# A change to a kernel

A Trainium2 kernel in raw Bass. Each change is traced through the code before it is run; then its result is given, and at the end why.

## The inputs

From the reference program:

~~~python
D_MODEL = 1024
BATCH = 1
SEQ = 256
DEPTH = 1
D_MIX = D_MODEL
CONV_CH = D_MIX // 2
CONV_WIDTH = 31
FOX_HEADS = 8
FOX_HEAD_DIM = 64
FOX_WIDTH = FOX_HEADS * FOX_HEAD_DIM
Q_BLOCK = 128
N_MEM = 256
MEM_HEADS = 4
MEM_HEAD_DIM = 128
MEM_INNER = MEM_HEADS * MEM_HEAD_DIM
D_FF = 4 * D_MODEL
EPS = 1e-6
NEG_INF = -1e30
IN_COLS = 2 * CONV_CH + 3 * FOX_WIDTH + FOX_HEADS
N_META = 16
D_MIX_2 = 2 * D_MODEL
SSD_HEAD_DIM = 64
SSD_HEADS = 24
D_SSD = SSD_HEADS * SSD_HEAD_DIM
SSD_GROUPS = 4
SSD_STATE = 128
SSD_CONV = 4
SSD_CHUNK = 128
D_XBC = D_SSD + 2 * SSD_GROUPS * SSD_STATE
D_SC = D_MIX_2 - D_SSD
SC_CONV = 3
D_IN = D_SSD + D_XBC + SSD_HEADS + 3 * D_SC
PEER_HEADS = 8
PEER_KEYS = 128
PEER_EXPERTS = PEER_KEYS * PEER_KEYS
PEER_TOPK = 16
PEER_QDIM = 256
PEER_HALF = PEER_QDIM // 2
PEER_BLOCK = 512
_drawn_inputs = setup_inputs
def setup_inputs(seed=0):
    out = dict(first_inputs(seed))
    for name, value in second_inputs(seed + 1).items():
        if name != "x":
            out[name + "_2"] = value
    return out
def setup_inputs(seed=0):
    import zlib
    import numpy as np
    out = dict(_drawn_inputs(seed))
    spreads = {}
    factors = {'conv_ln_b': 3.039, 'conv_ssd_b_2': 4.47, 'd_skip_2': 4.028, 'g_ffn_2': 3.04}
    for name, (base, spread) in spreads.items():
        noise = np.random.default_rng([zlib.crc32(name.encode()), seed]).standard_normal(out[name].shape)
        drawn = base * np.exp(spread * noise) if base else spread * noise
        out[name] = __import__('jax').numpy.asarray(drawn.astype(out[name].dtype))
    for name, factor in factors.items():
        out[name] = (out[name] * factor).astype(out[name].dtype)
    return out
~~~

## The kernel

This version passes the check below. Parts that the changes do not touch are left out, as marked.

~~~python
from contextlib import ExitStack
import numpy as np
import concourse.bass as bass
from concourse import mybir
P = 128
F32 = mybir.dt.float32
F32R = mybir.dt.float32r
U32 = mybir.dt.uint32
BF16 = mybir.dt.bfloat16
ACT = mybir.ActivationFunctionType
ALU = mybir.AluOpType
AX_X = mybir.AxisListType.X
D = 1024
KT = D // P
T = 256
TT = T // P
EPS = 1e-6
NEG = -1e30
SLOTS = 4
BLK = 1024
# ... lines 21 to 34 left out
PEER_H, TOPK, KEYS = 8, 16, 128
HK = PEER_H * TOPK
# ... lines 37 to 96 left out
class Steps:
# ... lines 98 to 103 left out
    def wait(self, n=None):
        self.eng.wait_ge(self.sem, self.n if n is None else n)
def build(nc, stream, gain_cols, cols, rows, post_gains, x, mem, meta, keys_in, out, h2_spill):
    ctx = ExitStack()
    with ctx:
# ... lines 109 to 115 left out
        wh = sb("wh", [P, SLOTS, BLK], F32R)
        wl = sb("wl", [P, SLOTS, BLK], F32R)
# ... lines 118 to 121 left out
        xh, xl = xhl[:, :, 0, :], xhl[:, :, 1, :]
# ... lines 123 to 208 left out
        eqs = at("eqs", [P, 2, TOPK, HK], 81920, BF16)
# ... lines 210 to 213 left out
        BV = at("BV", [P, TT, PEER_H, TOPK], 101376)
# ... lines 215 to 219 left out
        NAT = at("NAT", [P, TT, 3, HK], 111616)
        gsum = at("gsum", [P, 2, TT * PEER_H], 114688)
# ... lines 222 to 231 left out
        AO = ps("AO", [P, 2, 512])
# ... lines 233 to 239 left out
        w_used = sem("w_used")
# ... lines 241 to 252 left out
        tile_rstd, tile_scaled = sem("tile_rstd"), sem("tile_scaled")
# ... lines 254 to 256 left out
        tile_turned, tile_hi, tile_lo = sem("tile_turned"), sem("tile_hi"), sem("tile_lo")
# ... lines 258 to 288 left out
        top_sub, top_exp, top_nat, top_turn, top_T = (sem(n) for n in (
# ... lines 290 to 321 left out
        NORMS = (0, 2, 3, 4, 5)
        HALVES = (slice(0, D // 2), slice(D // 2, D))
# ... lines 324 to 362 left out
        def _(sp):
# ... lines 364 to 367 left out
            sp.dma_start(colp[:, :], cols).then_inc(par_in, 16)
# ... lines 369 to 418 left out
        def _(act):
            step = Steps(act, act_step)
            act.dma_start(gain[:, :], gain_cols).then_inc(gain_in, 16)
            def split(b0, j, i=0):
# ... lines 423 to 425 left out
                if not (type(i) is int and 4 * i + b < 4):
                    act.wait_ge(w_used, i * 4 + (b - 3))
                nc.scalar.copy(wh[:, s, :], raw[:, s, :]).then_inc(split_hi, 1)
# ... lines 429 to 461 left out
            def tile_high(n):
                for i in range(KT):
                    act.wait_ge(tile_turned, KT * NORMS.index(n) + i + 1)
                    nc.scalar.activation(xh[:, i, token_cols(n)], turn_bank(n, i)[:, 0:T], ACT.Copy,
                                         scale=gain[:, n * KT + i:n * KT + i + 1]).then_inc(tile_hi, 1)
# ... lines 467 to 480 left out
            def evac(name, j, dest, n=T, scale=1.0, i=0, func=ACT.Copy):
                e = A_BASE[name] + j
                act.wait_ge(w_used, i * 4 + (STREAM[name] + j + 1))
# ... lines 484 to 517 left out
            def fox_picks(h):
                nc.scalar.activation(FV[:, h:h + FOX_H // 2, :], row_pick[:, LO_ROW + FOX_H + h:LO_ROW + FOX_H + h + FOX_H // 2]
                                     [:, :, None].to_broadcast([P, FOX_H // 2, T]), ACT.Copy).then_inc(picked, 1)
            for j in range(8):
# ... lines 522 to 527 left out
                if j == 2:
                    act.wait_ge(f_z, 2)
                    step(nc.scalar.activation(stat[:, 32:48], stat[:, 32:48], ACT.Exp))
                    step.wait()
# ... lines 532 to 541 left out
            act.wait_ge(w_used, LAST["v"])
# ... lines 543 to 566 left out
            for s in range(8):
# ... lines 568 to 571 left out
                if s == 7:
                    values_high(s - 2)
                    act.wait_ge(w_used, LAST["mv"])
# ... lines 575 to 600 left out
            def post(p):
# ... lines 602 to 615 left out
                act.wait_ge(w_used, LAST[STAGE_BEFORE[p + 2]])
# ... lines 617 to 651 left out
            def mlp(name, n, hid, act_, ah, base):
                b0 = STREAM[name]
                def hidden(s, i):
                    b = b0 if type(i) is int and i + s == 0 else b0 + 2 * s - 1
                    act.wait_ge(w_used, i * 4 + (b + 1))
# ... lines 657 to 696 left out
            step.wait()
# ... lines 698 to 719 left out
            for j in range(12):
# ... lines 721 to 729 left out
                act.wait_ge(w_used, STREAM["z"] + 4 * g + 4)
                nc.scalar.activation(Z[:, :, 512 * g:512 * g + 512],
                                     Y[:, g % 2, :].rearrange("p (j c) -> p j c", j=TT), ACT.Silu).then_inc(z_out, 1)
            def sc_out(n):
                act.wait_ge(w_used, STREAM["sc"] + n + 1)
# ... lines 735 to 802 left out
            def hidden(c, b, s, i=0):
                act.wait_ge(w_used, i * 4 + (b + 1))
# ... lines 805 to 810 left out
            nc.scalar.activation(BV[:, :, :, :], BV[:, :, :, :], ACT.Exp).then_inc(top_exp, 1)
# ... lines 812 to 856 left out
            def both(c, s, i, first):
# ... lines 858 to 861 left out
                if type(c) is int and c == PAIRED - 1:
                    act.wait_ge(w_used, TAIL - 2)
# ... lines 864 to 890 left out
            def second(c, s, i, slot):
                if not (type(c) is int and c == 0):
                    act.wait_ge(w_used, c + (TAIL - 1))
# ... lines 894 to 915 left out
            nc.scalar.activation(fin_j[:, 0, :], fin_t[:, 0, :], ACT.Square, scale=D ** -0.5,
# ... lines 917 to 919 left out
            for m, h in enumerate(HALVES):
                act.wait_ge(fin_y, 2 + 2 * m)
                nc.scalar.activation(fin_j[:, 1, h], fin_t[:, 1, h], ACT.Square, scale=D ** -0.5,
# ... lines 923 to 926 left out
            for k in range(TT):
                act.wait_ge(fin_rstd, k + 1)
                act.wait_ge(fin_y, 3 + 2 * k)
                nc.scalar.activation(fin_x[:, k, HALVES[1]], fin_w[:, k, :], ACT.Copy,
                                     scale=stat[:, 12 + k:13 + k]).then_inc(fin_act, 1)
        @block.vector
        def _(dve):
            step = Steps(dve, vec_step)
            def split(b0, j, i=0):
# ... lines 936 to 938 left out
                nc.vector.tensor_tensor(wl[:, s, :], raw[:, s, :], wh[:, s, :].bitcast(F32), ALU.subtract)\
# ... lines 940 to 942 left out
                    split(b0 + 4, j)
            def mem_part(g):
                dve.wait_ge(norm_hi, g + 1)
                for i in range(2):
                    kt = 2 * g + i
                    ins = nc.vector.scalar_tensor_tensor(
                        out=ml[:, kt, :], in0=M[:, g % 2, T * i:T * i + T], scalar=gain[:, KT + kt:KT + kt + 1],
                        in1=mh[:, kt, :].bitcast(F32), op0=ALU.mult, op1=ALU.subtract)
# ... lines 951 to 956 stand in the diff
                inverse(8 + k, tile_rstd)
                if n and k == 0:
# ... lines 959 to 965 stand in the diff
                for i in range(KT):
                    dve.wait_ge(tile_hi, KT * NORMS.index(n) + i + 1)
                    nc.vector.scalar_tensor_tensor(
                        out=xl[:, i, token_cols(n)], in0=turn_bank(n, i)[:, 0:T],
                        scalar=gain[:, n * KT + i:n * KT + i + 1],
                        in1=xh[:, i, token_cols(n)].bitcast(F32), op0=ALU.mult, op1=ALU.subtract).then_inc(tile_lo, 1)
            def norm(n):
                tile_scale(n, 0)
# ... lines 974 to 979 left out
            def meta_low():
                dve.wait_ge(meta_hi, 1)
                for i in range(KT):
                    ins = nc.vector.scalar_tensor_tensor(
                        out=xl[:, i, 0:META], in0=meta_bank(i), scalar=gain[:, 4 * KT + i:4 * KT + i + 1],
                        in1=xh[:, i, 0:META].bitcast(F32), op0=ALU.mult, op1=ALU.subtract)
# ... lines 986 to 995 left out
            nc.vector.tensor_reduce(at_row, ident[:, :].rearrange("p (g r) -> p r g", r=ROWS_OF)[:, 0:LO_ROW + FOX_H, :],
                                    AX_X, ALU.add).then_inc(picked, 1)
            dve.wait_ge(picked, 1)
            nc.vector.tensor_reduce(row_pick[:, LO_ROW + 2 * FOX_H:GROUP_AT], at_row[:, LO_ROW:], AX_X, ALU.add)\
                .then_inc(picked, 1)
            nc.vector.tensor_tensor(row_pick[:, LO_ROW + FOX_H:LO_ROW + 2 * FOX_H], at_row[:, 0:FOX_H],
                                    at_row[:, LO_ROW:], ALU.add).then_inc(picked, 1)
            nc.vector.tensor_reduce(row_pick[:, GROUP_AT:GROUP_AT + SSD_G],
                                    ident[:, :].rearrange("p (g r) -> p g r", r=ROWS_OF), AX_X, ALU.add)\
# ... lines 1005 to 1021 left out
            def conv(k):
# ... lines 1023 to 1032 left out
                nc.vector.scalar_tensor_tensor(out=CV[:, c, :], in0=src,
                                               scalar=col("conv_w", c * CONV_W + w), in1=CV[:, c, :],
                                               op0=ALU.mult, op1=ALU.add).then_inc(conv_step, 1)
# ... lines 1036 to 1048 left out
            def forget(part):
                z8 = stat[:, 32:48].rearrange("p (j h) -> p j h", j=TT)
                zf = SQ[:, 0, 0:16].rearrange("p (j h) -> p j h", j=TT)
                if part == 0:
# ... lines 1053 to 1055 left out
                    step(nc.vector.tensor_tensor(zf, Y[:, 1, 0:16].rearrange("p (j h) -> p j h", j=TT),
                                                 bf[:, None, :].to_broadcast([P, TT, FOX_H]), ALU.add))
                    step.wait()
# ... lines 1059 to 1127 left out
            nc.vector.scalar_tensor_tensor(out=CV[:, :, :], in0=AO[:, 0, 0:T][:, None, :].to_broadcast([P, CT, T]),
                                           scalar=-1.0 / CONV_CH, in1=CV[:, :, :], op0=ALU.mult,
                                           op1=ALU.add).then_inc(ln_xc, 1)
# ... lines 1131 to 1134 left out
            nc.vector.tensor_scalar(v, AO[:, 1, 0:T], 1.0 / CONV_CH, EPS, ALU.mult, ALU.add).then_inc(ln_var, 1)
            dve.wait_ge(ln_rstd, 1)
            step(nc.vector.reciprocal(v, v))
            step.wait()
# ... lines 1139 to 1147 left out
            def post(p):
                def weighed_rows(k, h):
                    nc.vector.tensor_tensor(xn[:, k, h], Y[:, k, h], rowg[:, p, h], ALU.mult).then_inc(post_y, 1)
                def add_rows(k, h):
                    nc.vector.scalar_tensor_tensor(out=X[:, k, h], in0=xn[:, k, h], scalar=stat[:, 12 + k:13 + k],
                                                   in1=X[:, k, h], op0=ALU.mult, op1=ALU.add).then_inc(x_ready, 1)
# ... lines 1154 to 1204 left out
            def mlp(name, n, hid, act_, ah, al, func, free_base, base):
                b0 = STREAM[name]
                def hidden(c, s, i):
                    dve.wait_ge(hid_part, i * 2 + (base + s + 1))
                    nc.vector.tensor_tensor(hid[:, s, :], AO[:, s, 0:T], hid[:, s, :], ALU.add).then_inc(a_free, 1)
# ... lines 1210 to 1253 left out
            step.wait()
# ... lines 1255 to 1264 left out
            step.wait()
# ... lines 1266 to 1277 left out
            def conv4(i):
                for w in range(4):
                    for j in range(4):
# ... lines 1281 to 1284 left out
                        if w == 0:
                            bias = colp[:, bass.ds(i * 4 + (COL["ssd_b"] + j), 1)]
                            nc.vector.tensor_scalar(dst, src, wt, bias, ALU.mult, ALU.add).then_inc(xconv, 1)
                        else:
                            dve.wait_ge(xconv, i * 16 + (4 * w + j - 3))
                            nc.vector.scalar_tensor_tensor(out=dst, in0=src, scalar=wt, in1=dst,
                                                           op0=ALU.mult, op1=ALU.add).then_inc(xconv, 1)
# ... lines 1292 to 1322 left out
            def add_state(g, decayed):
                dve.wait_ge(st_prod, SSD_G + g + 1)
                step.wait(decayed)
                nc.vector.tensor_tensor(ST[:, GW * g:GW * g + GW], ST[:, GW * g:GW * g + GW],
                                        M[:, g % 2, 0:GW], ALU.add).then_inc(st_done, 1)
            def sc_split(n):
                split(STREAM["sc"] + 4, n)
            def sc_taps(k):
# ... lines 1331 to 1335 left out
                for w in range(3):
# ... lines 1337 to 1341 left out
                    else:
                        nc.vector.scalar_tensor_tensor(out=dst, in0=src, scalar=wt, in1=dst, op0=ALU.mult,
                                                       op1=ALU.add).then_inc(sc_u, 1)
# ... lines 1345 to 1361 left out
            def masked(c):
                dve.wait_ge(cb_prod, c + 1)
                nc.vector.tensor_tensor(CBM[:, :, :], M[:, 0, :].rearrange("p (g l) -> p g l", g=SSD_G),
                                        upper[:, None, :].to_broadcast([P, SSD_G, P]), ALU.mult).then_inc(cb_mask, 1)
# ... lines 1366 to 1393 left out
            for k in range(16):
# ... lines 1395 to 1422 left out
                if k in SC_TAPS_AT:
                    sc_taps(SC_TAPS_AT.index(k))
# ... lines 1425 to 1449 left out
            nc.vector.tensor_tensor(X[:, 0, :], X[:, 0, :], Y[:, 0, :], ALU.add).then_inc(x_ready, 1)
            for m, h in enumerate(HALVES):
                if m == 0:
                    dve.wait_ge(half_rows, 4)
                else:
                    dve.wait_ge(w_used, LAST["wout2"])
                nc.vector.tensor_tensor(X[:, 1, h], X[:, 1, h], Y[:, 1, h], ALU.add).then_inc(x_ready, 1)
# ... lines 1457 to 1460 left out
            def find_second(hs, seen):
                step.wait(seen)
# ... lines 1463 to 1465 left out
            for j in range(17):
# ... lines 1467 to 1473 left out
                if hs >= 0:
                    step.wait(first)
# ... lines 1476 to 1481 left out
                if hs >= 0:
                    step.wait(swapped)
# ... lines 1484 to 1487 left out
            def turn(ins, us):
                n = step(ins)
                turns[0] += us
                while turns[0] >= SPLIT_EVERY and turns[1] < FIRST_TURN:
                    split(P0 + 4, turns[1])
                    turns[0] -= SPLIT_EVERY
                    turns[1] += 1
                return n
            step.wait()
            V = V16[:, :, :, :].rearrange("p j (h s) k -> p j h s k", s=2)
            for j in range(TT):
                turn(nc.vector.tensor_copy(I16B[:, j, :, :, :].rearrange("p s a h -> p h s a"),
                                           I16[:, j, :, :].rearrange("p (h s) a -> p h s a", s=2)), 0.35)
            for j in range(TT):
                for a0, a1, w, o in ROWS:
                    n = a1 - a0
                    turn(nc.vector.tensor_tensor(
                        cand[:, j, :, o:o + n * w].rearrange("p h (a b) -> p h a b", a=n),
                        V[:, j, :, 0, a0:a1][:, :, :, None].to_broadcast([P, PEER_H, n, w]),
                        V[:, j, :, 1, 0:w][:, :, None, :].to_broadcast([P, PEER_H, n, w]), ALU.add), 0.2)
            best = [(cand[:, j, h, :], BR[:, j, h, :], PU[:, j, h, :]) for j in range(TT) for h in range(PEER_H)]
            for half in (slice(0, 8), slice(8, 16)):
                step.wait()
                for vals, top, pos in best:
                    turn(nc.vector.max(top[:, half], vals), 0.14)
                step.wait()
                for vals, top, pos in best:
                    turn(nc.vector.max_index(pos[:, half], top[:, half], vals), 0.27)
                if half.start == 0:
                    for vals, top, pos in best:
                        turn(nc.vector.match_replace(vals, top[:, half], vals, 3 * NEG), 0.27)
            BRV, BVV = (t[:, :, :, :].rearrange("p j h k -> p (j h) k") for t in (BR, BV))
            nc.vector.tensor_tensor(BVV, BRV, BRV[:, :, 0:1].to_broadcast([P, TT * PEER_H, TOPK]), ALU.subtract)\
                .then_inc(top_sub, 1)
            step.wait()
            pu = PU[:, :, :, :].rearrange("p j h k -> p j (h k)")
            turn(nc.vector.tensor_scalar(PD[:, 0, :, :], pu, 4, None, ALU.logical_shift_right), 0.29)
            turn(nc.vector.tensor_scalar(PD[:, 1, :, :], pu, 15, 16, ALU.bitwise_and, ALU.bitwise_or), 0.29)
            step.wait()
            turn(nc.vector.tensor_tensor(PD[:, 2, :, :], PD[:, 1, :, :], PD[:, 0, :, :], ALU.logical_shift_left), 0.45)
            step.wait()
            turn(nc.vector.tensor_scalar(PA[:, 0, :, :], PD[:, 2, :, :], 4, None, ALU.logical_shift_right), 0.29)
            turn(nc.vector.tensor_scalar(PD[:, 3, :, :], PD[:, 2, :, :], 15, None, ALU.bitwise_and), 0.29)
            step.wait()
            turn(nc.vector.tensor_tensor(PA[:, 1, :, :], PD[:, 3, :, :], PD[:, 0, :, :], ALU.logical_shift_right), 0.45)
            step.wait()
            turn(nc.vector.tensor_copy(PF[:, :, :, :].rearrange("p n j (k h) -> p (n j) k h", h=PEER_H),
                                       PA[:, :, :, :].rearrange("p n j (h k) -> p (n j) k h", h=PEER_H)), 0.5)
            dve.wait_ge(indexed, 2)
            for j in range(TT):
                if j:
                    dve.wait_ge(top_exp, 1)
# ... lines 1540 to 1545 stand in the diff
                                                 PF[:, half, j, :][:, None, :].to_broadcast([P, TOPK, HK]),
                                                 ranks[:, 1 - half:TOPK + 1 - half, :], ALU.is_equal), 1.25)
                step.wait()
                for half in range(2):
                    e = eqs[:, half, :, :].rearrange("p a (k h) -> p a k h", h=PEER_H)
# ... lines 1551 to 1568 stand in the diff
            dve.wait_ge(top_T, TT)
            def one_hots(c):
                s = c % 2
                if c >= 2:
                    dve.wait_ge(g_prod, c - 1)
                nc.vector.tensor_tensor(found[:, s, :, :, :], numbers[:, None, :, :].to_broadcast([P, 2 * RUNS, KEYS, PAIR]),
                                        picks[:, c, 0:2 * RUNS, None, :].to_broadcast([P, 2 * RUNS, KEYS, PAIR]), ALU.is_equal)\
                    .then_inc(hot2, 1)
                if c == 0:
                    parts_of_weights()
                dve.wait_ge(hot2, c + 1)
                for n in range(3):
                    ins = nc.vector.tensor_tensor(spread[:, s, n, :, :, :], found[:, s, 0:RUNS, :, :],
                                                  picks[:, c, (2 + n) * RUNS:(3 + n) * RUNS, None, :]
                                                  .to_broadcast([P, RUNS, KEYS, PAIR]), ALU.mult)
                ins.then_inc(hot, 1)
            def parts_of_weights():
                w = [picks[:, :, (2 + n) * RUNS:(3 + n) * RUNS, :].rearrange("p b h q -> p b (h q)") for n in range(3)]
                r = rest[:, :, :].rearrange("p j (b t) -> p (j b) t", t=BATCH)
                for j in range(TT):
                    b = slice(BATCHES // TT * j, BATCHES // TT * (j + 1))
                    step(nc.vector.tensor_tensor(r[:, b, :], M[:, j, 2 * P:3 * P].rearrange("p (b t) -> p b t", t=BATCH),
                                                 w[0][:, b, :], ALU.subtract))
                step.wait()
                step(nc.vector.tensor_copy(w[1], r))
                step.wait()
                step(nc.vector.tensor_tensor(w[2], r, w[1], ALU.subtract))
                step.wait()
# ... lines 1597 to 1610 left out
            step.wait()
# ... lines 1612 to 1637 left out
            def summed(c, s):
# ... lines 1639 to 1641 left out
                nc.vector.tensor_tensor(up_s[:, s, :], AO[:, s, 0:T], up_l[:, s, :], ALU.add).then_inc(a_free, 1)
# ... lines 1643 to 1683 left out
            nc.vector.tensor_tensor(fin_t[:, 0, :], fin_x[:, 0, :], Y[:, 0, :], ALU.add).then_inc(fin_y, 1)
            def gain_ahead(k):
                dve.wait_ge(fin_y, 1 + 3 * k)
                nc.vector.tensor_tensor(fin_w[:, k, :], fin_t[:, k, HALVES[1]], fin_g[:, HALVES[1]], ALU.mult)                    .then_inc(fin_y, 1)
            for m, h in enumerate(HALVES):
                dve.wait_ge(y_half, 2 + m)
                nc.vector.tensor_tensor(fin_t[:, 1, h], fin_x[:, 1, h], Y[:, 1, h], ALU.add).then_inc(fin_y, 1)
                gain_ahead(m)
            for k in range(TT):
# ... lines 1693 to 1695 left out
                nc.vector.scalar_tensor_tensor(out=fin_x[:, k, HALVES[0]], in0=fin_t[:, k, HALVES[0]],
                                               scalar=stat[:, 12 + k:13 + k], in1=fin_g[:, HALVES[0]],
                                               op0=ALU.mult, op1=ALU.mult).then_inc(fin_y, 1)
        @block.gpsimd
        def _(pool):
# ... lines 1701 to 1717 left out
            def inverse_root(dst, src, n, done):
                step(nc.gpsimd.tensor_scalar(dst, src, 1.0 / n, EPS, ALU.mult, ALU.add))
                step.wait()
                nc.gpsimd.tensor_tensor(dst, dst, neg_half[0:dst.shape[0], :].to_broadcast(list(dst.shape)), ALU.pow)\
                    .then_inc(done, 1)
            def with_eps(dst, src, done):
                nc.gpsimd.tensor_scalar(stat[:, dst:dst + 1], stat[:, src:src + 1], EPS, None, ALU.add).then_inc(done, 1)
# ... lines 1725 to 1730 left out
            for k in range(TT):
                pool.wait_ge(norm_ss, k + 1)
                inverse_root(stat[:, 8 + k:9 + k], stat[:, k:k + 1], D, norm_rstd)
# ... lines 1734 to 1739 left out
            for p in range(3):
                if p == 2:
# ... lines 1742 to 1744 left out
                    nc.gpsimd.tensor_tensor(RV[:, :, :], row_pick[:, LO_ROW + FOX_H:LO_ROW + FOX_H + HG][:, :, None]
                                            .to_broadcast([P, HG, P]), ones[:, None, :].to_broadcast([P, HG, P]),
                                            ALU.mult).then_inc(picked, 1)
                post(p)
                if p == 0:
                    pool.wait_ge(norm_ss, TT + 1)
                    inverse_root(stat[0:META, 10:11], stat[0:META, 2:3], D, norm_rstd)
            def bc(t, r, w=SSD_D):
                return t[:, :, None].to_broadcast([r, SSD_H, w])
# ... lines 1754 to 1800 left out
            def skip_and_gate(c, p):
                pool.wait_ge(y_add, 3 * c + p + 1)
                pool.wait_ge(xd_done, c + 1)
                step(nc.gpsimd.tensor_tensor(YO[c][:, part(p)], YO[c][:, part(p)], XT[:, c + 1, part(p)], ALU.add))
                step.wait()
                pool.wait_ge(z_out, 3)
                nc.gpsimd.tensor_tensor(YO[c][:, part(p)], YO[c][:, part(p)], Z[:, c, part(p)], ALU.mult)\
                    .then_inc(pool_gate, 1)
            for p in range(3):
                skip_and_gate(0, p)
            group_norm(0)
            skip_and_gate(1, 0)
            group_norm(1)
            pool.wait_ge(w_used, LAST["wout2"])
            pool.dma_start(keys[:, :, :], keys_in).then_inc(keys_land, 16)
# ... lines 1816 to 1822 stand in the diff
                           allow_small_or_imprecise_dtypes=True).then_inc(indexed, 1)
            pool.wait_ge(fin_ss, 2)
            with_eps(7, 5, fin_eps)
        @block.tensor
        def _(pe):
            def mm(o, a, b, start, stop):
                return nc.tensor.matmul(o, a, b, start=start, stop=stop)
            def wide(name, j, rh, rl, n, i=0):
# ... lines 1831 to 1836 left out
                wide_products(s, e % 2, rh, rl, n).then_inc(w_used, 1)
            def wide_into(o, s, rh, rl, n):
                for kt in range(KT):
                    h, l = wh[:, s, P * kt:P * kt + P], wl[:, s, P * kt:P * kt + P]
                    mm(o, h, rh[:, kt, 0:n], kt == 0, False)
                    mm(o, h, rl[:, kt, 0:n], False, False)
                    ins = mm(o, l, rh[:, kt, 0:n], False, kt == KT - 1)
# ... lines 1844 to 1846 left out
            def pair_products(s, bank, ready=None):
                o = AO[:, bank, :].rearrange("p (n t) -> p n t", n=2)
                for kt in range(KT):
                    if ready:
                        ready(kt)
                    h, l = wh[:, s, P * kt:P * kt + P], wl[:, s, P * kt:P * kt + P]
                    if kt < KT - 1:
                        mm(o, h, xhl[:, kt, :, 0:T], kt == 0, False)
                    ins = mm(o[:, 0, :], l, xh[:, kt, 0:T], False, False)
                    if kt == KT - 1:
                        ins = mm(o, h, xhl[:, kt, :, 0:T], False, True)
                return ins
            def flat(s, outs, ah, al, offs, first, last, second=None):
                for j in range(len(outs)):
                    if j and second:
                        second()
                    for n, o in enumerate(offs):
                        mm(outs[j][n], ah[j], wh[:, s, o:o + 512], first, False)
                        mm(outs[j][n], ah[j], wl[:, s, o:o + 512], False, False)
                        ins = mm(outs[j][n], al[j], wh[:, s, o:o + 512], False, last)
                return ins
            Y4 = [[Y[:, j, 0:512], Y[:, j, 512:1024]] for j in range(TT)]
            def flat_stage(name, kts, ah, al, ready):
                for i, kt in enumerate(kts[:-2]):
# ... lines 1871 to 1873 left out
                    flat(b % SLOTS, Y4, [ah[:, kt, P * j:P * j + P] for j in range(TT)],
                         [al[:, kt, P * j:P * j + P] for j in range(TT)], (0, 512), i == 0, False,
                         (lambda: pe.wait_ge(v_out, 2)) if i == 0 else None).then_inc(w_used, 1)
                m = len(kts) - 2
                last_two(name, lambda i: ah[:, kts[m + i], :], lambda i: al[:, kts[m + i], :], lambda i: ready(m + i))
            def half_block(b0, half, ah, al, c0, k, between=None):
                pe.wait_ge(split_lo, b0 + k + 1)
                for q in range(2):
# ... lines 1882 to 1884 left out
                    ins = flat((b0 + k) % SLOTS, [[Y4[half][j]] for j in range(TT)],
                               [ah[:, kt, c0 + P * j:c0 + P * j + P] for j in range(TT)],
                               [al[:, kt, c0 + P * j:c0 + P * j + P] for j in range(TT)],
                               (512 * q,), kt == 0, kt == KT - 1)
                ins.then_inc(w_used, 1)
# ... lines 1890 to 1895 left out
                    for k in range(TT):
                        ins = nc.tensor.transpose(M[:, g % 2, T * i + P * k:T * i + P * k + P],
                                                  xn[:, k, P * kt:P * kt + P], ident[:, :])
                ins.then_inc(norm_turned, 1)
            def keep_clock(n):
                for _ in range(n):
                    nc.tensor.transpose(M[:, 0, 0:P], ident[:, :], ident[:, :])
            def norm(n):
# ... lines 1904 to 1911 stand in the diff
                            ins.then_inc(tile_turned, 1)
            def meta_turn():
                pe.wait_ge(meta_scaled, 1)
                for i in range(KT):
                    ins = nc.tensor.transpose(meta_bank(i), xn[0:META, 2, P * i:P * i + P], ident[0:META, 0:META])
                ins.then_inc(meta_turned, 1)
            def first_wide(n, cols):
                name = FIRST[n]
# ... lines 1920 to 1932 stand in the diff
                pair_products(STREAM[name] % SLOTS, A_BASE[name] % 2, lambda kt: pe.wait_ge(
                    tile_lo, KT * NORMS.index(n) + kt + 1)).then_inc(w_used, 1)
            def last_two(name, ah, al, ready=None):
                blocks = (LAST[name] - 2, LAST[name] - 1)
                for n, b in enumerate(blocks):
                    pe.wait_ge(split_lo, b + 1)
                    if ready:
                        ready(n)
                    ins = flat(b % SLOTS, [Y4[0]], [ah(n)[:, 0:P]], [al(n)[:, 0:P]], (0, 512), False, n == 1)
                ins.then_inc(first_rows, 1)
                for half in range(2):
                    for n, b in enumerate(blocks):
                        ins = flat(b % SLOTS, [[Y4[1][half]]], [ah(n)[:, P:2 * P]], [al(n)[:, P:2 * P]], (512 * half,),
                                   False, n == 1)
                        if half:
                            ins.then_inc(w_used, 1)
                    if half == 0:
                        ins.then_inc(half_rows, 1)
            def thin(at, width, n):
                o = M[0:width, 1, 0:n]
                for kt in range(KT):
                    e = slice(at + width * kt, at + width * kt + width)
                    mm(o, thin_h[:, e], xh[:, kt, 0:n], kt == 0, False)
                    mm(o, thin_l[:, e], xh[:, kt, 0:n], False, False)
                    ins = mm(o, thin_h[:, e], xl[:, kt, 0:n], False, kt == KT - 1)
# ... lines 1958 to 1967 left out
            for j in range(1, 8):
                wide("ag", j, xh, xl, T)
            pe.wait_ge(thin_lo, 1)
            thin(0, FOX_H, T)
            for j in range(8):
                wide("qk", j, xh, xl, T)
# ... lines 1974 to 1977 left out
                if j == 5:
                    pe.wait_ge(line_cols, 4)
                    o = Y[:, 1, 512:512 + T]
                    mm(o[:, 0:P], FA[:, 0, :], upper[:, :], True, True)
                    mm(o[:, P:], FA[:, 0, :], ones[:, :], True, False)
                    mm(o[:, P:], FA[:, 1, :], upper[:, :], False, True).then_inc(f_prod, 1)
            for k in range(4):
                half_block(STREAM["v"], 0, xh, xl, 0, k)
            def logits(g):
# ... lines 1987 to 1991 left out
                if kind != "mem":
                    q = slice(0, P) if kind == "first" else slice(P, T)
                    first = e + 4 * m
                    mm(o, FS[:, q], FV[:, first:first + 2 * n - 1:2, 0:w], True, False)
                    mm(o[:, :, w - P:], ident_r[:, :], mask[:, None, :].to_broadcast([P, n, P]), False, False)
                for i, (h, j, w) in enumerate(members(g)):
                    if kind == "mem":
                        ins = mm(o[:, i, :], MQ[:, h, P * j:P * j + P], MK[:, h, :], True, True)
                    else:
                        r = slice(FOX_D * e, FOX_D * e + FOX_D)
                        ins = mm(o[:, i, :], QK[r, h // 2, P * j:P * j + P], QK[r, CT + h // 2, 0:w], False, i == n - 1)
# ... lines 2003 to 2011 left out
            def values(g):
# ... lines 2013 to 2015 left out
                for i, (h, j, w) in enumerate(members(g)):
                    vals, v = (MV, h) if groups[g][0] == "mem" else (V, h // 2)
                    for kt in range(w // P):
                        ins = mm(value_bank(g)[:, P * i:P * i + P], vals[:, kt, P * v:P * v + P],
# ... lines 2020 to 2025 left out
            def row_sums(bank, src):
                for c in range(CT):
                    ins = mm(AO[:, bank, 0:T], ones[:, :], src[:, c, :], c == 0, c == CT - 1)
# ... lines 2029 to 2081 left out
            def mlp(name, n, ah, al, base):
                b0 = STREAM[name]
                def up(s, i, bank):
# ... lines 2085 to 2087 left out
                    pair_products(b % SLOTS, bank).then_inc(w_used, 1)
                def down(b, s, i, first, last):
                    pe.wait_ge(split_lo, i * 4 + (b + 1))
                    pe.wait_ge(hid_lo, i * 2 + (base + s + 1))
                    flat(b % SLOTS, Y4, [ah[:, s, P * j:P * j + P] for j in range(TT)],
                         [al[:, s, P * j:P * j + P] for j in range(TT)], (0, 512), first, last).then_inc(w_used, 1)
# ... lines 2094 to 2139 left out
            def turn(n):
                if n >= len(turned):
                    return
                _, r, t0, q = turned[n]
                pe.wait_ge(xsilu, q + 1)
                if n >= 2:
                    pe.wait_ge(tr_out, n - 1)
                for i in range(4):
                    ins = nc.tensor.transpose(M[0:r, n % 2, P * i:P * i + P], XS[:, 4 * q + i, t0:t0 + r],
                                              ident[:, :])
                ins.then_inc(tr_in, 1)
# ... lines 2151 to 2156 left out
            def sc_wide(n):
# ... lines 2158 to 2165 left out
                wide_into(sc_bank(n)[:, 0:TM - SC_FROM], b % SLOTS, xh[:, :, SC_FROM:], xl[:, :, SC_FROM:],
                          TM - SC_FROM).then_inc(w_used, 1)
# ... lines 2168 to 2184 left out
            def seg(k):
# ... lines 2186 to 2192 left out
                h = slice(3 * (s % 2), 3 * (s % 2) + 3)
                mm(AO[:, 0, 0:3 * P], RG[:, c, s // 2, :], RV[:, h, :].rearrange("p a b -> p (a b)"), True, False)
                mm(AO[:, 0, 0:3 * P].rearrange("p (a b) -> p a b", a=3), ident_r[:, :],
                   RM[:, None, :].to_broadcast([P, 3, P]), False, True).then_inc(seg_prod, 1)
            def from_state(c, g):
# ... lines 2198 to 2208 left out
                mm(M[:, (g + 1) % 2, 0:GW], XS[:, XS_T + SSD_G + g, tokens(c)], ST[:, GW * g:GW * g + GW],
# ... lines 2210 to 2225 left out
            for k in range(16):
# ... lines 2227 to 2232 left out
                if c == 1 and s in (0, 2, 5):
                    pe.wait_ge(y_add, (0, 2, 5).index(s) + 1)
                for t in range(3):
                    h = 3 * s + t
                    ins = mm(yd[:, SSD_D * h:SSD_D * h + SSD_D], MM[:, k % 2, t, :],
# ... lines 2238 to 2248 left out
                if k in SC_AT:
                    sc_wide(3 + SC_AT.index(k))
# ... lines 2251 to 2260 left out
            for j in range(14):
# ... lines 2262 to 2277 left out
                ins.then_inc(w_used, 1)
# ... lines 2279 to 2287 left out
            def scores(hs):
# ... lines 2289 to 2293 left out
                for j in range(TT):
                    ins = mm(M[:, hs % 2, P * j:P * j + P], QP[:, hs, P * j:P * j + P], keys[:, hs, :], True, True)
                ins.then_inc(s_prod, 1)
            for j in range(16):
                if j:
                    wide("wq", j, xh, xl, T)
                    scores(j - 1)
                else:
                    first_wide(5, T)
            scores(15)
            def up(s, b, bank, e, i=0):
                pe.wait_ge(split_lo, i * 4 + (b + 1))
                wide_products(b % SLOTS, bank, xh, xl, T).then_inc(w_used, 1)
            with pe.Fori(0, EXP_AT // 4) as i:
                for s in range(4):
                    pe.wait_ge(a_free, i * 4 + (A_BASE["peer"] + s - 1))
                    up(s, P0 + s, s % 2, 0, i)
# ... lines 2311 to 2317 stand in the diff
                    ins = nc.tensor.transpose(M[:, j, P * n:P * n + P], NAT[:, j, n, :], ident[:, :])
            ins.then_inc(top_turn, 1)
            for c in range(FIRST_TURN, PLAIN):
                pe.wait_ge(a_free, A_BASE["peer"] + c - 1)
                up(c, P0 + c, c % 2, 0)
            def with_gates(c, s, i=0):
                pe.wait_ge(a_free, i * 4 + (A_BASE["peer"] + PLAIN + s - 1))
                up(s, P0 + PLAIN + s, (PLAIN + s) % 2, 0, i)
                if not (type(c) is int and c < 2):
# ... lines 2327 to 2329 left out
                for t in range(BATCH):
                    h, q = divmod(t, PAIR)
                    for n in range(3):
                        ins = mm(Y[:, s % 2, KEYS * t:KEYS * t + KEYS], found[:, s % 2, RUNS + h, :, q],
# ... lines 2334 to 2344 left out
            def down(n, b, s, i, first, last):
                pe.wait_ge(split_lo, i * 4 + (b + 1))
                pe.wait_ge(hid_lo, n + (FF_CHUNKS + 1))
                flat(b % SLOTS, Y4, [peer_ah[:, s, P * j:P * j + P] for j in range(TT)],
                     [peer_al[:, s, P * j:P * j + P] for j in range(TT)], (0, 512), first, last).then_inc(w_used, 1)
            def both(c, s, i, first):
                pe.wait_ge(a_free, c + (A_BASE["peer"] + AHEAD - 1))
                pe.wait_ge(split_lo, i * 4 + (P0 + AHEAD + 2 * s + 1))
                pair_products((P0 + AHEAD + 2 * s) % SLOTS, s).then_inc(w_used, 1)
# ... lines 2354 to 2373 left out
def kernel(**inputs):
# ... lines 2375 to 2377 left out
    def wide_blocks(w):
        return w.reshape(KT, P, -1, P).transpose(2, 1, 0, 3).reshape(-1, P, BLK)
# ... lines 2380 to 2408 left out
    gain_cols = np.concatenate([on_partitions(a[k], KT) for k in (
        "norm_mix_pre", "norm_memkv", "norm_mem_pre", "norm_mlp_pre", "g_mix_2", "g_ffn_2")], 1)
    cols = np.concatenate([
# ... lines 2412 to 2414 left out
        w_in[:, c3:c4].reshape(KT, P, FOX_H).transpose(1, 0, 2).reshape(P, -1),
        w2[:, z2:z3].reshape(KT, P, SSD_H).transpose(1, 0, 2).reshape(P, -1)], 1)
# ... lines 2417 to 2419 left out
    arrays = {
        "in_stream": stream, "in_gains": gain_cols, "in_cols": cols, "in_rows": rows, "in_post": post,
        "in_x": a["x"][0].reshape(TT, P, D).transpose(1, 0, 2), "in_mem": a["mem"][0].reshape(TT, P, D).transpose(1, 0, 2),
# ... lines 2423 to 2427 left out
    out = nc.dram_tensor("out_x", (P, TT, D), F32, kind="ExternalOutput").ap()
    spill = nc.dram_tensor("h2_spill", (P, TT, D), F32).ap()
# ... lines 2430 to 2433 left out
    return np.ascontiguousarray(got.transpose(1, 0, 2).reshape(1, T, D))
~~~

## The check

Each version is built for the chip and then run in the instruction-level simulator with its race detector on. The run must end, and the outputs must be finite and agree with the reference within bounds. A version can fail by a data race, a semaphore race, a deadlock, NaN or inf, wrong values, a read of memory that it has not written, or a refusal by the build. The simulator fills memory that was never written with NaN and refuses most reads of bytes that still belong to an earlier tile.

## Change 1, to the kernel above

~~~diff
--- before.py
+++ after.py
@@ -951,6 +951,7 @@
                 ins.then_inc(norm_lo, 1)
             def inverse(c, done):
                 return nc.vector.reciprocal(stat[:, c:c + 1], stat[:, c:c + 1]).then_inc(done, 1)
+            PIECES = ((slice(0, D),), (slice(0, D // 4), slice(D // 4, D // 2), slice(D // 2, D)))
             def tile_scale(n, k):
                 q = NORMS.index(n)
                 dve.wait_ge(tile_root, 2 * q + k + 1)
@@ -959,7 +960,7 @@
                     dve.wait_ge(tile_ss, 3 * q + 2)
                     nc.vector.tensor_scalar(stat[:, 11:12], stat[:, 1:2], EPS, None, ALU.add).then_inc(tile_eps, 1)
                 dve.wait_ge(tile_rstd, 2 * q + k + 1)
-                for h in HALVES if k else (slice(0, D),):
+                for h in PIECES[k]:
                     nc.vector.tensor_scalar(xn[:, k, h], X[:, k, h], stat[:, 8 + k:9 + k], None, ALU.mult)\
                         .then_inc(tile_scaled, 1)
             def tile_low(n):
@@ -1540,6 +1541,13 @@
                     turn(nc.vector.tensor_reduce(gsum[:, 0, :], BVV, AX_X, ALU.add), 0.4)
                     step.wait()
                     turn(nc.vector.reciprocal(gsum[:, 1, :], gsum[:, 0, :]), 0.25)
+                    step.wait()
+                    for w in range(TT):
+                        nc.vector.tensor_tensor(NAT[:, w, 2, :].rearrange("p (k h) -> p k h", h=PEER_H),
+                                                BV[:, w, :, :].rearrange("p h k -> p k h"),
+                                                gsum[:, 1, PEER_H * w:PEER_H * w + PEER_H][:, None, :]
+                                                .to_broadcast([P, TOPK, PEER_H]), ALU.mult).then_inc(top_nat, 1)
+                    dve.wait_ge(top_nat, 2)
                 step.wait()
                 for half in range(2):
                     turn(nc.vector.tensor_tensor(eqs[:, half, :, :],
@@ -1551,18 +1559,15 @@
                     turn(nc.vector.tensor_tensor(
                         e, e, I16B[:, j, half, :, :][:, :, None, :].to_broadcast([P, TOPK, TOPK, PEER_H]), ALU.mult),
                         1.25)
-                for n in (8, 4, 2, 1):
+                for n in (8, 4, 2):
                     step.wait()
                     for half in range(2):
                         a, b = eqs[:, half, 0:n, :], eqs[:, half, n:2 * n, :]
-                        out_ = NAT[:, j, half, :][:, None, :] if n == 1 else a
-                        turn(nc.vector.tensor_tensor(out_, a, b, ALU.add), n * 0.07 + 0.1)
-            step.wait()
-            for j in range(TT):
-                nc.vector.tensor_tensor(NAT[:, j, 2, :].rearrange("p (k h) -> p k h", h=PEER_H),
-                                        BV[:, j, :, :].rearrange("p h k -> p k h"),
-                                        gsum[:, 1, PEER_H * j:PEER_H * j + PEER_H][:, None, :]
-                                        .to_broadcast([P, TOPK, PEER_H]), ALU.mult).then_inc(top_nat, 1)
+                        turn(nc.vector.tensor_tensor(a, a, b, ALU.add), n * 0.07 + 0.1)
+                step.wait()
+                for half in range(2):
+                    nc.vector.tensor_tensor(NAT[:, j, half, :][:, None, :], eqs[:, half, 0:1, :], eqs[:, half, 1:2, :],
+                                            ALU.add).then_inc(top_nat, 1)
             while turns[1] < FIRST_TURN:
                 split(P0 + 4, turns[1])
                 turns[1] += 1
@@ -1816,7 +1821,7 @@
             pool.wait_ge(x_ready, 12)
             pool.dma_start(h2_spill, X[:, :, :]).then_inc(spilled, 16)
             pool.wait_ge(spilled, 16)
-            pool.wait_ge(tile_scaled, 3 * len(NORMS))
+            pool.wait_ge(tile_scaled, 4 * len(NORMS))
             nc.gpsimd.iota(numbers[:, :, :], [[1, KEYS], [0, PAIR]], base=0, channel_multiplier=0,
                            allow_small_or_imprecise_dtypes=True).then_inc(indexed, 1)
             nc.gpsimd.iota(ranks[:, :, :], [[1, TOPK + 1], [0, HK]], base=0, channel_multiplier=0,
@@ -1904,8 +1909,10 @@
                 q = NORMS.index(n)
                 for k in range(TT):
                     for i in range(KT):
-                        if i % (KT // 2) == 0:
-                            pe.wait_ge(tile_scaled, 3 * q + 1 + (0 if k == 0 else 1 + 2 * i // KT))
+                        if k == 0 and i == 0:
+                            pe.wait_ge(tile_scaled, 4 * q + 1)
+                        if k and i in (0, KT // 4, KT // 2):
+                            pe.wait_ge(tile_scaled, 4 * q + 2 + 4 * i // KT)
                         ins = nc.tensor.transpose(turn_bank(n, i)[:, P * k:P * k + P], xn[:, k, P * i:P * i + P],
                                                   ident[:, :])
                         if k:
@@ -1920,13 +1927,17 @@
                 s, e = STREAM[name] % SLOTS, A_BASE[name] % 2
                 pe.wait_ge(split_lo, STREAM[name] + 1)
                 o = AO[:, e, 0:cols]
+                def low_of_rows(kt):
+                    pe.wait_ge(tile_lo, KT * NORMS.index(n) + kt + 1)
+                    return mm(o, wh[:, s, P * kt:P * kt + P], xl[:, kt, 0:cols], False, kt == KT - 1)
+                pe.wait_ge(tile_lo, KT * NORMS.index(n) + 1)
                 for kt in range(KT):
-                    pe.wait_ge(tile_lo, KT * NORMS.index(n) + kt + 1)
-                    h, l = wh[:, s, P * kt:P * kt + P], wl[:, s, P * kt:P * kt + P]
-                    mm(o, h, xh[:, kt, 0:cols], kt == 0, False)
-                    mm(o, h, xl[:, kt, 0:cols], False, False)
-                    ins = mm(o, l, xh[:, kt, 0:cols], False, kt == KT - 1)
-                ins.then_inc(w_used, 1)
+                    pe.wait_ge(tile_hi, KT * NORMS.index(n) + kt + 1)
+                    mm(o, wh[:, s, P * kt:P * kt + P], xh[:, kt, 0:cols], kt == 0, False)
+                    mm(o, wl[:, s, P * kt:P * kt + P], xh[:, kt, 0:cols], False, False)
+                    if kt:
+                        low_of_rows(kt - 1)
+                low_of_rows(KT - 1).then_inc(w_used, 1)
             def first_pair(n):
                 name = FIRST[n]
                 pe.wait_ge(split_lo, STREAM[name] + 1)
@@ -2311,7 +2322,7 @@
             for c in range(EXP_AT, FIRST_TURN):
                 pe.wait_ge(a_free, A_BASE["peer"] + c - 1)
                 up(c, P0 + c, c % 2, 0)
-            pe.wait_ge(top_nat, TT)
+            pe.wait_ge(top_nat, 3 * TT)
             pe.wait_ge(s_out, 16)
             for j in range(TT):
                 for n in range(3):
~~~

### Trace

1. The hunks in order.
 - `PIECES` is a new Python tuple; k = 0 has one piece, and k = 1 has columns 0:256, 256:512 and 512:1024.
 - The `tile_scale` loop runs over `PIECES[k]`, touching `xn`, `X`, `stat` and `tile_scaled`.
 - In the j = 1 prologue, the `NAT[:, w, 2, :]` products move in from after the loop, with `top_nat` increments and `dve.wait_ge(top_nat, 2)`.
 - The adds tree stops at n = 2. The last add writes `NAT[:, j, half, :]` and increments `top_nat` instead of the step semaphore. The trailing `step.wait()` and products go.
 - The Pool wait on `tile_scaled` becomes 4 * 5 = 20.
 - PE `norm` gets new thresholds on `tile_scaled`.
 - `first_wide` waits on `tile_hi` for the high products and delays each low product by one kt. It touches AO bank e, `wh`, `wl`, `xh`, `xl`, `tile_lo` and `w_used`.
 - The PE wait on `top_nat` becomes 6.

2. `tile_scaled` counts. Each norm adds 1 + 3 = 4, so norm q starts from 4q. For q = 0, k = 0 brings 1, and the pieces of k = 1 bring 2, 3 and 4. PE at k = 0, i = 0 waits 4q + 1. At k = 1, `4 * i // KT` gives 0 for i = 0, 1 for i = 2 and 2 for i = 4, so the thresholds are 4q + 2, 4q + 3 and 4q + 4. Transposes i = 0, 1 read columns 0:256, i = 2, 3 read 256:512, and i = 4..7 read 512:1024. Each lies inside the piece just waited for. For the last norm q = 4 the final wait is 20.

3. Is the dropped wait at k = 0, i = 4 needed? The old expression gave 3q + 1 for both i = 0 and i = 4 at k = 0, so the second wait was a repeat. Pool's 20 equals the total of five norms, so `numbers` is still written only after the last scaling. Other waits on `tile_scaled` could stand only in omitted lines; the printed consumers are all renumbered.

4. `first_wide` arithmetic. kt = 0 issues wh·xh with start True and then wl·xh. kt = 1 issues wh·xh, wl·xh, then the low product of kt 0. The pattern continues to kt = 7, which issues the low product of kt 6; the final call issues the low product of kt 7 with stop True. That is 24 products, as before. Only the first has start, which the Trainium skill's PSUM page requires: a later `first_mm` in that bank would clear the bits and lose the partial sum. The last matmul carries the `w_used` increment, and MATMULs complete in program order by the TensorE page, so slot release still covers all reads of `wh` and `wl`.

5. Does PE now read `xh` or `xl` before its writer finishes? ACT writes `xh[:, i, token_cols(n)]` and increments `tile_hi`, and PE waits KT*q + kt + 1 on it. The low product waits the matching `tile_lo`. Can AO bank e still hold a transposed tile under reading? `turn_bank` is not printed. The old loop made its first AO write after `tile_lo` reached KT*q + 1. The new line `pe.wait_ge(tile_lo, KT * NORMS.index(n) + 1)` stands before the first matmul, so the first write has the same guard. Old writes for kt = 0 also ran while later tiles were being read, so no bank is newly entered earlier.

6. When `cols` spans the meta columns, `xh[:, kt, 0:META]` comes from ACT under `meta_hi`, not `tile_hi`. DVE's `meta_low` opens with `dve.wait_ge(meta_hi, 1)`. If it precedes `tile_low(4)`, the retained first `tile_lo` wait orders all meta writes before the first matmul. The call order is left out. The old first matmul read those same columns after exactly this `tile_lo` value, and later kt's were no better covered unless DVE interleaved the two functions, which are separate loops. This closes on the retained wait.

7. `top_nat` sequence on DVE. The j = 0 tail increments twice (2), the j = 1 prologue twice (4), the j = 1 tail twice (6). PE waits `3 * TT` = 6, so all six NAT rows of `for n in range(3)` are written. Can `dve.wait_ge(top_nat, 2)` be met by the wrong increments? All six come from one in-order DVE queue, so the first two are always the j = 0 tail adds. The value 2 therefore means the j = 0 tail is done, not the prologue products.

8. Is that the needed meaning? The j = 0 tail reads `eqs[:, half, 0:1, :]` and `1:2`, without stepping. The j = 1 `is_equal` overwrites `eqs`. The wait of 2 stands before it, so the tail's reads are finished. The prologue products read `BV` and `gsum` and write `NAT[:, w, 2, :]`; none of these is written by the j = 1 body. `BV` is final after `dve.wait_ge(top_exp, 1)`, and `gsum[:, 1]` after the added `step.wait()`.

9. Tree values. After n = 8, 4 and 2, `eqs[:, half, 0:2]` holds two partial rows; `step.wait()` precedes the tail add of row 0 and row 1 into fp32 NAT. This matches the former n = 1 trip, and the operands keep their shapes. NAT occupies 2*3*128*4 = 3072 bytes from 111616 to 114688, where `gsum` begins, so the two do not overlap.

10. The removed final `step.wait()`: does later work overwrite `eqs`, `BV` or `gsum` too soon? `one_hots` follows `dve.wait_ge(top_T, TT)`, after the transposes that PE starts at `top_nat` 6. The last stepped adds are covered by the `step.wait()` before the tail. The intervening `split` calls touch `wl`.

11. `turn` accounting. The n = 1 trip used to add 2 * 0.17 = 0.34 per j, so a split may move later, past the j = 1 wait for `top_exp`. ACT's Exp sits after some `hidden` work that needs PE's `up` and so `split_lo`. Could one split fewer before that wait starve the chain? `SPLIT_EVERY`, `EXP_AT` and the position of the Exp are not fully printed. The `turn` calls before that point sum to over 28 µs even without the `cand` rows, and only a count at the very edge would lose the needed split. This stays an unresolved small risk; the closing `while turns[1] < FIRST_TURN` issues all remaining splits.

12. Weighing. Counts, pieces and accumulation flags agree with their waits. The riskiest new access is the j = 1 overwrite of `eqs` after unstepped tail reads, closed by `dve.wait_ge(top_nat, 2)`. The early `xh` matmuls are closed by `tile_hi` and the retained `tile_lo` wait. The remaining doubt is the split placement of step 11 and any omitted wait on `tile_scaled`. The forecast is a pass.

Verdict before the run: it passes the check (chance of passing: 84 in 100).

### Result

The version passed the check.

## Why change 1 passed

A near version failed with a data race:

~~~text
PsumBankConflict: PSUM bank conflict (core 0): PE WRITE(AO) and the earlier DVE READ(AO) both use PSUM bank 4, partitions 0-31, and nothing orders them: the earlier instruction is DVE instruction #14 and engine PE is only synchronized with DVE instructions through #13.
[cut]
~~~

From that version to this one:

~~~diff
--- before.py
+++ after.py
@@ -1931,4 +1931,5 @@
                     pe.wait_ge(tile_lo, KT * NORMS.index(n) + kt + 1)
                     return mm(o, wh[:, s, P * kt:P * kt + P], xl[:, kt, 0:cols], False, kt == KT - 1)
+                pe.wait_ge(tile_lo, KT * NORMS.index(n) + 1)
                 for kt in range(KT):
                     pe.wait_ge(tile_hi, KT * NORMS.index(n) + kt + 1)
~~~

The easiest place to break was the reordered `first_wide`. Its first matmul into `o = AO[:, e, 0:cols]` reads only `wh` and `xh`, so `tile_hi` looks sufficient beside the `split_lo` wait. The same PSUM bank, however, can still hold a transposed tile that DVE reads in `tile_low` through `in0=turn_bank(n, i)[:, 0:T]`.

The line that keeps it right is `pe.wait_ge(tile_lo, KT * NORMS.index(n) + 1)` before the loop. The old loop waited for the same value before its first write, so no AO write moves ahead of that DVE read.

The near version lacks only this line. Its PE writes for kt = 0 and kt = 1 come before `low_of_rows(0)` waits on `tile_lo`. The message reports a PE WRITE(AO) against an earlier DVE READ(AO) in PSUM bank 4, with PE ordered only through DVE instruction #13 while the reader is #14. That reader is likely the first `tile_low` instruction; `turn_bank` is not printed.

The rule is in the message and on the Trainium skill's PSUM page: two engines must be kept apart by bank and quadrant, not by address.

`top_nat` closes by count: 2 + 2 + 2 = 6, and the 2 that DVE waits for covers the j = 0 tail reads of `eqs`.

On a chip. No chip run of this version is shown, and a pass in the simulator leaves that open.

The trace in hindsight. The forecast was right. Step 5 decided it: it asked whether the AO bank could still be under reading and closed on the retained `tile_lo` wait, the very line the near version lacks. The recounts hold: 4 * 5 = 20 for `tile_scaled`, 24 products, 3072 bytes for `NAT`, 6 for `top_nat`, and about 28.3 for the `turn` calls of step 11 without `cand`. Steps 3, 5, 6 and 11 rested partly on left-out lines: other waits on `tile_scaled`, `turn_bank`, the order of `meta_low` and `tile_low`, and `SPLIT_EVERY`. The pass settles for this check the split placement of step 11 and the unseen `tile_scaled` waits. The near run supports the unseen aliasing of AO that step 5 allowed for.

To carry over. When matmuls are moved ahead of a wait because their operands do not need it, check whether that wait also released the output PSUM bank from another engine's read, and keep a wait for that before the first write.
